# A change to a kernel

A Trainium2 kernel in raw Bass. Each change is traced through the code before it is run; then its result is given, and at the end why.

## The inputs

From the reference program:

~~~python
D_MODEL = 1024
BATCH = 1
SEQ = 256
DEPTH = 2
N_MIXERS = 4
N_PER_MIXER = tuple((DEPTH - m + N_MIXERS - 1) // N_MIXERS for m in range(N_MIXERS))
PLE_DIM = 256
ROPE_THETA = 10000.0
EPS = 1e-6
Q_BLOCK = 128
D_FF = (-((-8 * D_MODEL) // 3) + 255) // 256 * 256
GLA_HEADS = 4
GLA_DK = D_MODEL // 2
GLA_DV = D_MODEL
GLA_HK = GLA_DK // GLA_HEADS
GLA_HV = GLA_DV // GLA_HEADS
GLA_RANK = 16
GLA_TAU = 16.0
GLA_CHUNK = 64
GLA_IN = 2 * GLA_DK + 2 * GLA_DV + 2 * GLA_RANK
DIFF_HEAD_DIM = 64
DIFF_HEADS = D_MODEL // (2 * DIFF_HEAD_DIM)
DIFF_IN = 3 * D_MODEL
SSD_D_INNER = 2 * D_MODEL
SSD_HEAD_DIM = 64
SSD_HEADS = SSD_D_INNER // SSD_HEAD_DIM
SSD_GROUPS = 8
SSD_STATE = 128
SSD_CONV = 5
SSD_CHUNK = 128
SSD_CONV_DIM = SSD_D_INNER + 2 * SSD_GROUPS * SSD_STATE
SSD_IN = SSD_D_INNER + SSD_CONV_DIM + 2 * SSD_HEADS
DIL_PAIRS = ((128, 1), (512, 4), (2048, 16))
DIL_GROUPS = len(DIL_PAIRS)
DIL_HEADS = 16
DIL_HEAD_DIM = 64
DIL_WIDTH = DIL_HEADS * DIL_HEAD_DIM
def setup_inputs(seed=0):
    out = dict(first_inputs(seed))
    for name, value in second_inputs(seed + 1).items():
        if name != "x":
            out[name + "_2"] = value
    return out
def setup_inputs(seed=0):
    import zlib
    import numpy as np
    out = dict(_drawn_inputs(seed))
    spreads = {}
    factors = {'ple_norm': 4.369,
     'gla_b_gate_f': 8.0,
     'gla_b_gate_b': 8.0,
     'diff_lam_q1': 4.683,
     'diff_lam_k1': 6.922,
     'diff_lam_q2': 3.745,
     'diff_lam_k2': 6.36,
     'norm_g_2': 4.069,
     'q_norm_g_2': 8.0,
     'k_norm_g_2': 8.0}
    for name, (base, spread) in spreads.items():
        noise = np.random.default_rng([zlib.crc32(name.encode()), seed]).standard_normal(out[name].shape)
        drawn = base * np.exp(spread * noise) if base else spread * noise
        out[name] = jnp.asarray(drawn.astype(out[name].dtype))
    for name, factor in factors.items():
        out[name] = (out[name] * factor).astype(out[name].dtype)
    return out
~~~

## The kernel

This version passes the check below. Parts that the changes do not touch are left out, as marked.

~~~python
import math
from contextlib import ExitStack
import numpy as np
import concourse.bass as bass
from concourse import mybir
from concourse.alu_op_type import AluOpType as ALU
F32 = mybir.dt.float32
F32R = mybir.dt.float32r
U32 = mybir.dt.uint32
ACT = mybir.ActivationFunctionType
AXX = mybir.AxisListType.X
P = 128
SEQ, D = 256, 1024
TT = SEQ // P
KT = D // P
NW = 512
EPS = 1e-6
FF = (-((-8 * D) // 3) + 255) // 256 * 256
FKT = FF // P
FT = FF // 256
PLE = 256
HALF = D // 2
GLA_H, GLA_HK, GLA_HV, GLA_C, GLA_R = 4, 128, 256, 64, 16
GLA_K = GLA_H * GLA_HK
DF_H, DF_HD = 8, 64
LAMBDA_INIT = 0.8 - 0.6 * math.exp(-0.3)
MB_H, MB_HD = 16, 64
CONV_K = 3
IN, OUT = KT // 2, [KT // 4] * 4
LAYER = [IN] * FT + [FKT // 2] * 2 + [IN, 1] * 2
TILES = [1] + [IN] * 6 + [IN] * 2 + LAYER
GLA_IN, GLA_OUT, FFN_IN0 = 0, 7, 9
# ... lines 33 to 41 stand in the diff
TILES += [IN] * 8 + [IN] * 2
CV_OUT = CV_IN + 8
MB_IN = CV_OUT + 2
TILES += [IN] * 8 + OUT
MB_OUT = MB_IN + 8
END = [0]
for _n in TILES:
# ... lines 49 to 51 left out
AHEAD = 6
def plan(first, tiles, steps):
    base = END[first]
# ... lines 55 to 67 stand in the diff
    _steps.setdefault(_u, []).append(_step)
MB_PLAN = plan(MB_IN, 8, _steps)
MB_QK = (0, 1, 3, 4)
C_NORM, C_GLA, C_DF, C_QG, C_KG, C_CONV, N_COLS = 0, 64, 66, 67, 68, 69, 69 + KT * CONV_K
K_ID, K_TRI, K_MASK, K_COS, K_SIN, K_DIST, N_CONST = 0, 128, 384, 640, 768, 896, 896 + 384
R_GQ, R_GK, R_LAM, N_ROWS = 0, 128, 256, 512
T_BANKS = (4, 5, 6, 7)
class Count:
    def __init__(self, sem):
        self.sem, self.value, self.turn, self.rate = sem, {}, None, {}
    def up(self, name, by=1):
        self.value[name] = self.value.get(name, 0) + by
        return self.value[name]
    def wait(self, eng, name, value):
        if self.turn is not None:
            eng.wait_ge(self.sem(name), self.turn * self.rate[name] + value)
        elif value > 0:
            eng.wait_ge(self.sem(name), value)
    def enter(self, turn, rate):
        self.turn, self.rate, self.before = turn, rate, dict(self.value)
# ... lines 88 to 93 left out
def build(nc, stream, x, p, cols_d, rows_d, consts_d, wgate_d, out):
    ctx = ExitStack()
    with ctx:
        def sb(name, shape, dt=F32, scope=ctx):
            return scope.enter_context(nc.sbuf_tensor(name, shape, dt))
        sems = {}
        def sem(name):
            if name not in sems:
                sems[name] = ctx.enter_context(nc.semaphore(name))
            return sems[name]
        bank = [ctx.enter_context(nc.psum_tensor(f"bank{b}", [P, NW], F32)) for b in range(8)]
# ... lines 105 to 108 left out
        X = (sb("x_hi", [P, KT, SEQ], F32R), sb("x_lo", [P, KT, SEQ], F32R))
        Y = (sb("y_hi", [P, KT, SEQ], F32R), sb("y_lo", [P, KT, SEQ], F32R))
        PT = (sb("p_hi", [P, 2, SEQ], F32R), sb("p_lo", [P, 2, SEQ], F32R))
        p_tok = sb("p_tok", [P, 2, TT, PLE])
        cols = sb("cols", [P, N_COLS])
# ... lines 114 to 119 left out
        neg_half = sb("neg_half", [P, 16])
        rstd_q = sb("rstd_q", [P, TT])
        ident = consts[:, K_ID:K_ID + P]
# ... lines 123 to 127 left out
        qkT = sb("gla_qkT", [P, 2, GLA_H * SEQ], scope=s)
# ... lines 129 to 152 left out
        sig = sb("ple_gate", [P, TT, NW], scope=s)
        gated = sb("ple_gated", [P, TT, NW], scope=s)
        s.close()
# ... lines 156 to 173 stand in the diff
        cu = sb("cv_u", [P, 2, SEQ + CONV_K - 1], scope=s)
        cc = sb("cv_c", [P, 4, SEQ], scope=s)
        s.close()
        s = phase()
        mtok = sb("mb_tok", [P, 2, TT, NW], scope=s)
        msq = sb("mb_sq", [P, TT, NW], scope=s)
# ... lines 180 to 183 left out
        mss = sb("mb_ss", [P, 3, TT * 8], scope=s)
# ... lines 185 to 193 left out
        def layer(n):
            return (FFN_IN0, FFN_OUT0, PLE0) if n == 0 else (FFN_IN1, FFN_OUT1, PLE1)
        @block.sync
        def _(sp):
# ... lines 198 to 212 left out
            for half in range(2):
                sp.wait_ge(sem("h_new"), 28 + 2 * (half + 1))
                sp.dma_start(out.rearrange("(t p) d -> p t d", p=P)[:, :, half * HALF:(half + 1) * HALF],
                             h[:, :, half * HALF:(half + 1) * HALF]).then_inc(sem("out_done"), 16)
            sp.wait_ge(sem("out_done"), 32)
# ... lines 218 to 232 stand in the diff
                    .then_inc(sem("pool_step"), 1)
                c.wait(pool, "pool_step", c.up("pool_step"))
                power(ms[:, j, 0, :], ms[:, j, 1, :], rstd[:, j, :], TT, 1.0 / D).then_inc(sem("rstd"), 1)
            nc.gpsimd.memset(neg_half[:, :], -0.5).then_inc(sem("pool_step"), 1)
            c.wait(pool, "pool_step", c.up("pool_step"))
            row_norm(0)
            pool.wait_ge(sem("rstd"), 1)
            nc.gpsimd.tensor_scalar(rstd_q[:, :], rstd[:, 0, :], GLA_HK ** -0.5, None, ALU.mult)\
                .then_inc(sem("rstd_q"), 1)
            pool.wait_ge(sem("gla_sq"), TT * GLA_H)
# ... lines 243 to 255 stand in the diff
                pool.wait_ge(sem("mb_ss"), TT * (t + 1))
                power(mss[:, 0, :], mss[:, 1, :], mss[:, 2, :], TT * 8, 1.0 / MB_HD).then_inc(sem("mb_rstd"), 1)
        @block.scalar
        def _(act):
            c = Count(sem)
            pos = [0]
            A = nc.scalar.activation
            def split_to(end):
                for u in range(pos[0], min(end, UNITS)):
                    c.wait(act, f"raw{u % RAW}", 16 * (u // RAW + 1))
                    if u >= RING:
                        c.wait(act, "w_used", u - RING + 1)
                    w = 256 if u == 0 else 2 * NW
                    A(whi[:, u % RING, 0:w], raw[:, u % RAW, 0:w], ACT.Copy).then_inc(sem("w_hi"), 1)
                pos[0] = max(pos[0], min(end, UNITS))
            def lhs_hi(dst, gain, banks):
                for b in banks:
                    c.wait(act, "lhs_filled", c.up("lhs_filled"))
                    kt = 2 * (b - T_BANKS[0])
                    for k in range(2):
                        scale = 1.0 if gain is None else gain(kt + k)
                        last = A(dst[0][:, kt + k, :], bank[b][:, k * SEQ:(k + 1) * SEQ], ACT.Copy, scale=scale)
# ... lines 278 to 283 stand in the diff
                for t in range(TT):
                    c.wait(act, "stats", c.value.get("stats", 0))
                    A(junk[:, :], h[:, t, half * HALF:(half + 1) * HALF], ACT.Square,
                      accum_out=stats[:, j, half, t:t + 1]).then_inc(sem("stats"), 1)
                    c.up("stats")
            def next_lhs(j, dst, tile):
# ... lines 290 to 296 left out
            def evacuate(tile, j, dst, width, signal, func=ACT.Copy, scale=None):
                split_to(END[tile + 1] + AHEAD)
                act.wait_ge(sem("rstd"), j + 1)
                c.wait(act, "w_used", END[tile + 1])
                for t in range(TT):
                    A(dst(t), bank[2 * (tile % 2) + t][:, 0:width], func,
                      scale=(scale if scale is not None else rstd[:, j, :])[:, t:t + 1]).then_inc(sem(signal), 1)
# ... lines 304 to 339 left out
            for g in range(4):
                act.wait_ge(sem("gla_head"), 2 * (g // 2) + 2)
                for k in range(2):
                    c.wait(act, "gla_sq", c.value.get("gla_sq", 0))
                    hd = 2 * (g // 2) + k
                    A(junk[:, 0:GLA_HV], bank[2 * (g % 2) + g // 2][:, k * GLA_HV:(k + 1) * GLA_HV], ACT.Square,
                      accum_out=oss[:, 0, (g % 2) * GLA_H + hd:(g % 2) * GLA_H + hd + 1]).then_inc(sem("gla_sq"), 1)
                    c.up("gla_sq")
            lhs_hi(Y, lambda kt: cols[:, C_GLA + kt % 2:C_GLA + kt % 2 + 1], T_BANKS)
# ... lines 349 to 355 stand in the diff
                    for k in range(TT):
                        A(sg[:, (t - tin) % 2, k, :], bank[2 * (t % 2) + k][:, 0:256], ACT.Silu,
                          scale=rstd[:, j, k:k + 1]).then_inc(sem("ffn_silu"), 1)
# ... lines 359 to 383 left out
                for half in range(2):
# ... lines 385 to 392 left out
                    if half == 0:
                        split_to(END[t + 2] + 2 + AHEAD)
                        lhs_hi(Y if src is X else X, norm_gain(j + 1), (4, 5))
                        squares(j + 1, 0)
                split_to(END[tple + 4] + 1 + AHEAD)
# ... lines 398 to 458 stand in the diff
                c.wait(act, "w_used", END[t + 1])
                for k in range(TT):
                    A(cact[:, (t - CV_IN) % 2, k, 0, :], bank[2 * (t % 2) + k][:, 2 * P:3 * P], ACT.Copy,
                      scale=rstd[:, 6, k:k + 1])
                    A(cact[:, (t - CV_IN) % 2, k, 1, :], bank[2 * (t % 2) + k][:, 3 * P:4 * P], ACT.Silu,
                      scale=rstd[:, 6, k:k + 1]).then_inc(sem("cv_act"), 1)
# ... lines 465 to 483 left out
                        act.wait_ge(sem("mb_ss"), TT * m)
                    act.wait_ge(sem("mb_in"), TT * (t + 1))
                    for k in range(TT):
                        A(msq[:, k, :], mtok[:, m % 2, k, :], ACT.Square).then_inc(sem("mb_sq"), 1)
# ... lines 488 to 526 left out
        def _(dve):
# ... lines 528 to 530 left out
            def split_to(end):
                for u in range(pos[0], min(end, UNITS)):
                    c.wait(dve, "w_hi", u + 1)
                    w = 256 if u == 0 else 2 * NW
                    V.tensor_tensor(wlo[:, u % RING, 0:w], raw[:, u % RAW, 0:w],
                                    whi[:, u % RING, 0:w].bitcast(F32), ALU.subtract).then_inc(sem("w_lo"), 1)
                pos[0] = max(pos[0], min(end, UNITS))
# ... lines 538 to 544 left out
                            .then_inc(sem("lhs"), 1)
# ... lines 546 to 550 left out
                    last.then_inc(sem("lhs"), 1)
            def norm_gain(j):
                return lambda kt: cols[:, C_NORM + j * KT + kt:C_NORM + j * KT + kt + 1]
            def residual(tile, half):
                split_to(END[tile + 1] + AHEAD - 2)
                c.wait(dve, "w_used", END[tile + 1])
                for t in range(TT):
                    V.tensor_tensor(h[:, t, half * HALF:(half + 1) * HALF], h[:, t, half * HALF:(half + 1) * HALF],
                                    bank[2 * (tile % 2) + t][:, :], ALU.add).then_inc(sem("h_new"), 1)
            def mixer_out(tile, j, dst):
                residual(tile, 0)
                split_to(END[tile + 1] + 2 + AHEAD)
# ... lines 563 to 568 stand in the diff
            V.memset(zT[32:33, :], 1.0).then_inc(sem("gla_ones"), 1)
            split_to(END[2] + AHEAD)
            dve.wait_ge(sem("gla_zT_filled"), 1)
            V.tensor_copy(zT[0:32, :], bank[4][0:32, 0:SEQ]).then_inc(sem("gla_zT"), 1)
            split_to(END[3] + AHEAD)
            for g in range(4):
                dve.wait_ge(sem("gla_ln"), g + 1)
                V.scalar_tensor_tensor(la[:, g % 2, (g // 2) * GLA_K:(g // 2 + 1) * GLA_K], bank[T_BANKS[g]][:, :],
                                       0.0, gtmp[:, g, :], ALU.min, ALU.subtract).then_inc(sem("gla_la"), 1)
# ... lines 578 to 641 left out
                def product(t):
                    split_to(END[t + 1] + AHEAD)
                    for k in range(TT):
                        c.wait(dve, "ffn_silu", c.up("ffn_silu"))
                        V.scalar_tensor_tensor(mid[:, (t - tin) % 2, k, :], bank[2 * (t % 2) + k][:, 256:512],
                                               rstd[:, j, k:k + 1], sg[:, (t - tin) % 2, k, :],
                                               ALU.mult, ALU.mult).then_inc(sem("ffn_mid"), 1)
# ... lines 649 to 692 left out
                                        gated[:, k, :], ALU.add).then_inc(sem("h_new"), 1)
# ... lines 694 to 700 left out
            for w in range(2):
                for m in range(2):
# ... lines 703 to 707 left out
                    V.tensor_tensor(rot[:, w, 1, :, lo + HD2:hi], sin[:, :, HD2:DF_HD],
                                    g[:, 0:HD2].unsqueeze(1).to_broadcast([P, TT, HD2]), ALU.mult)\
                        .then_inc(sem("df_rot"), 1)
            lrow = rows[:, R_LAM:R_LAM + 4 * DF_HD].rearrange("p (a b e) -> p a b e", a=2, b=2)
            V.tensor_tensor(do[:, 0, 0:2 * DF_HD].rearrange("p (a e) -> p a e", a=2),
                            lrow[:, :, 0, :], lrow[:, :, 1, :], ALU.mult).then_inc(sem("df_lam"), 1)
# ... lines 714 to 720 stand in the diff
                                    AXX, ALU.add).then_inc(sem(sig_ss), 1)
            def head_unit(t, tok, ss, sig_rstd, signal):
                dve.wait_ge(sem(sig_rstd), t + 1)
                for k in range(TT):
# ... lines 725 to 743 stand in the diff
                                                   sn[:, m, u, :].unsqueeze(1).to_broadcast([P, 4, HD2]), ALU.mult)
                    last.then_inc(sem("df_swap"), 1)
                    dve.wait_ge(sem("df_swap"), TT * t + k + 1)
# ... lines 747 to 806 stand in the diff
                split_to(END[t + 1] + AHEAD)
                for k in range(TT):
                    c.wait(dve, "cv_act", c.up("cv_act"))
                    for m in range(2):
                        src = bank[2 * (t % 2) + k][:, (1 - m) * P:(2 - m) * P]
# ... lines 812 to 821 left out
                def step(ins):
                    ins.then_inc(sem("cv_step"), 1)
                    c.wait(dve, "cv_step", c.up("cv_step"))
# ... lines 825 to 878 left out
            def mb_y(g):
                dve.wait_ge(sem("mb_o"), 2 * (g + 1))
                dve.wait_ge(sem("mb_in"), TT * (7 + g))
                V.tensor_tensor(mz[:, :, g * NW:(g + 1) * NW], mz[:, :, g * NW:(g + 1) * NW],
                                mo[:, :, g * NW:(g + 1) * NW], ALU.mult).then_inc(sem("mb_y"), 1)
# ... lines 884 to 890 stand in the diff
                    mb_max(arg)
                elif step == "av" and arg % 4 == 3:
                    mb_o(arg)
# ... lines 894 to 901 left out
        def _(pe):
            c = Count(sem)
            T = nc.tensor
            free = {}
            def claim(b):
                if b in free:
                    c.wait(pe, *free[b])
            def product(tile, lhs, signal, kt0=0, need=None, hooks=(), width=NW, by=1, beside=None, part=None):
                pair = 2 * (tile % 2)
                hooks = dict(hooks)
                n = TILES[tile]
                for k in range(n):
                    if beside is not None:
                        beside(END[tile] + k)
                    if k in hooks:
                        hooks[k]()
                    if k == 0 and part != 1:
                        claim(pair)
                        claim(pair + 1)
                    if need is not None and need[k] is not None:
                        c.wait(pe, *need[k])
                    u = END[tile] + k
                    c.wait(pe, "w_lo", u + 1)
                    each = 2 if width == NW else KT
                    for t in range(TT):
                        for kk in range(each):
                            kt = kt0 + 2 * k + kk
# ... lines 929 to 938 left out
            def lhs_T(src, banks):
                need = []
                for b in banks:
                    claim(b)
                    for k in range(2):
                        for t in range(TT):
                            kt = 2 * (b - T_BANKS[0]) + k
# ... lines 946 to 949 left out
                    need.append(free[b])
                return need
# ... lines 952 to 962 stand in the diff
                product(tile + 1, lhs, signal, hooks=[(2, lambda: got.extend(h_T(0, version)))])
                return got
            pe.wait_ge(sem("consts_in"), 16)
            pe.wait_ge(sem("x_in"), 16)
            need = lhs_T(h, T_BANKS)
# ... lines 968 to 1137 left out
                c.up("h_new", 4)
                return half1
            half = ffn(0, X, got)
# ... lines 1141 to 1205 stand in the diff
                claim(b)
                for m in range(2):
                    for tt in range(TT):
# ... lines 1209 to 1292 left out
def _units(w, tiles):
    k = w.shape[0]
    return np.concatenate([w[:, t].reshape(k // 256, 2, P, NW).transpose(0, 2, 1, 3).reshape(k // 256, P, 2 * NW)
                           for t in tiles])
def _plain(n):
    return [slice(t, t + NW) for t in range(0, n, NW)]
def _ordered(width, *tiles):
    return [slice(t * width, (t + 1) * width) for t in tiles]
def _parts(w):
    return np.concatenate([_units(w[k:k + HALF], _plain(D)) for k in (0, HALF)])
# ... lines 1303 to 1309 left out
    up = same & (i[:, None] <= i[None, :])
    down = same & (i[:, None] >= i[None, :])
    strict = same & (i[:, None] > i[None, :])
    half = DF_HD // 2
# ... lines 1314 to 1322 left out
def kernel(**inputs):
# ... lines 1324 to 1330 left out
    def layer(n):
        gate, proj = _units(a["ple_w_gate"][n], _plain(D)), _units(a["ple_w_proj"][n], _plain(D))
        return [_units(a["ffn_w_in"][n], _grouped(2 * FF, 2, 256)), _units(a["ffn_w_out"][n], _plain(D)),
# ... lines 1334 to 1340 stand in the diff
             a["ple_norm"][1], a["norm_g_2"][0], a["norm_g_2"][1]]
    cols = np.concatenate(
        [g.reshape(-1, P).T for g in norms + [a["gla_g_out"][0], a["diff_g_sub"][0]]]
# ... lines 1344 to 1360 left out
~~~

## The check

Each version is built for the chip and then run in the instruction-level simulator with its race detector on. The run must end, and the outputs must be finite and agree with the reference within bounds. A version can fail by a data race, a semaphore race, a deadlock, NaN or inf, wrong values, a read of memory that it has not written, or a refusal by the build. The simulator fills memory that was never written with NaN and refuses most reads of bytes that still belong to an earlier tile.

## Change 1, to the kernel above

~~~diff
--- before.py
+++ after.py
@@ -33,9 +33,9 @@
 FFN_OUT0 = FFN_IN0 + FT
 PLE0 = FFN_OUT0 + 2
 DF_IN = PLE0 + 4
-TILES += [IN] * 6 + [IN] * 2 + LAYER
+TILES += [IN] * 6 + OUT + LAYER
 DF_OUT = DF_IN + 6
-FFN_IN1 = DF_OUT + 2
+FFN_IN1 = DF_OUT + 4
 FFN_OUT1 = FFN_IN1 + FT
 PLE1 = FFN_OUT1 + 2
 CV_IN = PLE1 + 4
@@ -55,13 +55,31 @@
     found = [(base + u, 1, n, step, arg) for u, row in steps.items() for n, (step, arg) in enumerate(row)]
     found += [(END[first + t + 1], 2, 0, "tile", t) for t in range(tiles)]
     return [(u, step, arg) for u, _, _, step, arg in sorted(found, key=lambda x: x[:3])]
+_steps = {1: [("second", 0)], 17: [], 18: []}
+for _n, _u in enumerate(((5, 6, 8), (8, 10, 13), (13, 15, 17), (18, 16, 18))):
+    for _step, _at in zip(("sums", "rope", "qkT"), _u):
+        _steps.setdefault(_at, []).append((_step, _n))
+_steps.setdefault(21, []).extend([("av", _h) for _h in range(4)] + [("osq", 0)])
+_steps.setdefault(25, [])
+for _h in range(DF_H):
+    _u = 14 + _h if _h < 4 else 15 + _h
+    for _step, _at in (("scores", _u), ("soft", _u + 1), ("aT", _u + 2)):
+        _steps.setdefault(_at, []).append((_step, _h))
+_steps.setdefault(22, []).append(("osums", 0))
+_steps.setdefault(23, []).append(("norm", 0))
+_steps.setdefault(24, []).append(("half", 0))
+_steps[25].extend([("av", _h) for _h in range(4, DF_H)] + [("osq", 1)])
+_steps.setdefault(26, []).append(("osums", 1))
+_steps.setdefault(27, []).append(("norm", 1))
+_steps.setdefault(28, []).append(("half", 1))
+DF_PLAN = plan(DF_IN, 6, _steps)
 _steps = {1: [("second", 0)]}
 for _h in range(MB_H):
     _u = 12 + _h if _h < 8 else 16 + _h
     _pT = _u + (3 if _h < 12 else 2)
     for _step, _at in (("scores", _u), ("exp", _u + 1), ("pT", _pT), ("av", _pT + (2 if _h < 14 else 1))):
         _steps.setdefault(_at, []).append((_step, _h))
-for _n, _u in enumerate(((4, 6, 7), (8, 10, 11), (17, 19, 20), (20, 22, 23))):
+for _n, _u in enumerate(((4, 6, 8), (8, 10, 12), (17, 19, 20), (20, 22, 23))):
     for _step, _at in zip(("sums", "unit", "qkT"), _u):
         _steps.setdefault(_at, []).append((_step, _n))
 for _u, _step in ((29, ("z", 0)), (31, ("half", 0)), (34, ("z", 1)), (35, ("half", 1))):
@@ -156,18 +174,18 @@
         s = phase()
         dtok = sb("df_tok", [P, 2, TT, NW], scope=s)
         dsq = sb("df_sq", [P, TT, NW], scope=s)
-        dm2 = sb("df_m2", [P, TT, NW], scope=s)
+        dp = sb("df_p", [P, 2, 2, TT, SEQ], scope=s)
+        daT = sb("df_aT", [P, 4, NW], scope=s)
+        dm2 = sb("df_m2", [P, NW], scope=s)
         dT = sb("df_qkT", [P, 2, DF_H, SEQ], scope=s)
         dv = sb("df_v", [P, TT, D], scope=s)
         do = sb("df_o", [P, TT, D], scope=s)
         rot = sb("df_rot", [P, 2, 2, TT, P], scope=s)
         dss = sb("df_ss", [P, 3, TT * 8], scope=s)
-        dstat = sb("df_stat", [P, 2, 16], scope=s)
+        dqr = sb("df_q_rstd", [P, 2, TT * 8], scope=s)
+        dstat = sb("df_stat", [P, DF_H, 16], scope=s)
         lam = sb("df_lam", [P, 8], scope=s)
         s.close()
-        dp = dtok[:, :, :, :].rearrange("p a t n -> p (a t n)").rearrange("p (b c q k) -> p b c q k", b=2, c=2, q=TT)
-        da = dsq[:, :, :].rearrange("p b (q k) -> p b q k", q=TT)
-        daT = dm2
         s = phase()
         cact = sb("cv_act", [P, 2, TT, 2, P], scope=s)
         cprod = sb("cv_prod", [P, 2, TT, 2, P], scope=s)
@@ -218,15 +236,12 @@
         @block.gpsimd
         def _(pool):
             c = Count(sem)
-            def power(src, mean, dst, n, scale, gain=None):
-                nc.gpsimd.tensor_scalar(mean, src, scale, EPS, ALU.mult, ALU.add).then_inc(sem("pool_step"), 1)
+            def step(ins):
+                ins.then_inc(sem("pool_step"), 1)
                 c.wait(pool, "pool_step", c.up("pool_step"))
-                last = nc.gpsimd.tensor_tensor(dst, mean, neg_half[:, 0:n], ALU.pow)
-                if gain is not None:
-                    last.then_inc(sem("pool_step"), 1)
-                    c.wait(pool, "pool_step", c.up("pool_step"))
-                    last = nc.gpsimd.tensor_scalar(dst, dst, gain, None, ALU.mult)
-                return last
+            def power(src, mean, dst, n, scale, eps=EPS):
+                step(nc.gpsimd.tensor_scalar(mean, src, scale, eps, ALU.mult, ALU.add))
+                return nc.gpsimd.tensor_tensor(dst, mean, neg_half[:, 0:n], ALU.pow)
             def row_norm(j):
                 pool.wait_ge(sem("stats"), 4 * (j + 1))
                 nc.gpsimd.tensor_tensor(ms[:, j, 0, :], stats[:, j, 0, :], stats[:, j, 1, :], ALU.add)\
@@ -243,13 +258,23 @@
             power(oss[:, 0, :], oss[:, 1, :], oss[:, 2, :], TT * GLA_H, 1.0 / GLA_HV).then_inc(sem("gla_rstd"), 1)
             for j in (1, 2, 3):
                 row_norm(j)
-            for t in range(4):
-                pool.wait_ge(sem("df_ss"), TT * (t + 1))
-                power(dss[:, 0, :], dss[:, 1, :], dss[:, 2, :], TT * 8, 1.0 / DF_HD).then_inc(sem("df_rstd"), 1)
+            for m in range(4):
+                pool.wait_ge(sem("df_ss"), TT * (m + 1))
+                dst, by = (dqr[:, m // 3, :], DF_HD ** 0.5) if m in (0, 3) else (dss[:, 2, :], 1.0)
+                power(dss[:, 0, :], dss[:, 1, :], dst, TT * 8, by * by / DF_HD, by * by * EPS)\
+                    .then_inc(sem("df_rstd"), 1)
             for g in range(2):
+                r0 = dstat[:, 4 * g:4 * g + 4, 12:14].rearrange("p a q -> p q a")
+                view = [dss[:, n, 0:8].rearrange("p (q a) -> p q a", q=TT) for n in range(3)]
+                pool.wait_ge(sem("df_recip"), 2 * 4 * (g + 1))
+                if g:
+                    pool.wait_ge(sem("df_y"), 1)
+                step(nc.gpsimd.tensor_tensor(view[1], r0, r0, ALU.mult))
                 pool.wait_ge(sem("df_oss"), TT * (g + 1))
-                power(dss[:, 0, 0:8], dss[:, 1, 0:8], dss[:, 2, 0:8], 8, 1.0 / (2 * DF_HD), 1.0 - LAMBDA_INIT)\
-                    .then_inc(sem("df_orstd"), 1)
+                step(nc.gpsimd.tensor_tensor(view[0], view[0], view[1], ALU.mult))
+                by = 1.0 / (1.0 - LAMBDA_INIT)
+                step(power(dss[:, 0, 0:8], dss[:, 1, 0:8], dss[:, 2, 0:8], 8, by * by / (2 * DF_HD), by * by * EPS))
+                nc.gpsimd.tensor_tensor(view[2], view[2], r0, ALU.mult).then_inc(sem("df_orstd"), 1)
             for j in (4, 5, 6, 7):
                 row_norm(j)
             for t in range(4):
@@ -278,6 +303,13 @@
                     last.then_inc(sem("lhs_hi"), 1)
             def norm_gain(j):
                 return lambda kt: cols[:, C_NORM + j * KT + kt:C_NORM + j * KT + kt + 1]
+            def mixer_lhs(j, dst, out):
+                split_to(END[out + 4] - 1 + AHEAD + 1)
+                lhs_hi(dst, norm_gain(j), (4, 5))
+                squares(j, 0)
+                split_to(END[out + 4] + 1 + AHEAD)
+                lhs_hi(dst, norm_gain(j), (6, 7))
+                squares(j, 1)
             def squares(j, half):
                 if j:
                     act.wait_ge(sem("h_new"), 4 * (j - 1) + 2 * (half + 1))
@@ -349,7 +381,10 @@
             def ffn(n, src):
                 tin, tout, tple = layer(n)
                 j = 3 * n + 1
-                next_lhs(j, src, tin - 2)
+                if n == 0:
+                    next_lhs(j, src, tin - 2)
+                else:
+                    mixer_lhs(j, src, tin - 4)
                 def tile(t):
                     split_to(END[t + 1] + AHEAD)
                     c.wait(act, "w_used", END[t + 1])
@@ -398,61 +433,68 @@
                 lhs_hi(Y if src is X else X, norm_gain(j + 1), (6, 7))
                 squares(j + 1, 1)
             ffn(0, X)
-            for t in range(6):
-                dst = (lambda k, t=t: dtok[:, t % 2, k, :]) if t < 4 else \
-                    (lambda k, t=t: dv[:, k, (t - 4) * NW:(t - 3) * NW])
-                split_to(END[DF_IN + t] + 1 + AHEAD)
-                if 2 <= t < 4:
+            def df_tile(t):
+                if t >= 4:
+                    evacuate(DF_IN + t, 3, lambda k: dv[:, k, (t - 4) * NW:(t - 3) * NW], NW, "df_in")
+                    return
+                if t >= 2:
                     act.wait_ge(sem("df_T_filled"), 2 * (t - 1))
-                if t >= 2:
-                    for b in range(2):
-                        g = 2 * (t - 2) + b
-                        act.wait_ge(sem("df_T_filled"), g + 1)
-                        hd = 4 * ((t - 2) % 2) + 2 * b
-                        A(dT[:, (t - 2) // 2, hd:hd + 2, :],
-                          bank[T_BANKS[g % 4]][:, :].rearrange("p (a s) -> p a s", a=2), ACT.Copy)\
-                            .then_inc(sem("df_T"), 1)
-                evacuate(DF_IN + t, 3, dst, NW, "df_in")
-                if t < 4:
-                    if t:
-                        act.wait_ge(sem("df_ss"), TT * t)
-                    act.wait_ge(sem("df_in"), TT * (t + 1))
-                    for k in range(TT):
-                        A(dsq[:, k, :], dtok[:, t % 2, k, :], ACT.Square).then_inc(sem("df_sq"), 1)
+                evacuate(DF_IN + t, 3, lambda k: dtok[:, t % 2, k, :], NW, "df_in")
+                if t:
+                    act.wait_ge(sem("df_ss"), TT * t)
+                act.wait_ge(sem("df_in"), TT * (t + 1))
+                for k in range(TT):
+                    A(dsq[:, k, :], dtok[:, t % 2, k, :], ACT.Square).then_inc(sem("df_sq"), 1)
+            def df_qkT(t):
+                for b in range(2):
+                    act.wait_ge(sem("df_T_filled"), 2 * t + b + 1)
+                    hd = 4 * (t // 2) + 2 * b
+                    A(dT[:, (0, 1, 1, 0)[t], hd:hd + 2, :], bank[6 + b][:, :].rearrange("p (a s) -> p a s", a=2),
+                      ACT.Copy).then_inc(sem("df_T"), 1)
             def df_exp(hd):
-                act.wait_ge(sem("df_max"), 3 * (hd + 1))
                 if hd >= 2:
-                    act.wait_ge(sem("df_a"), 2 * (hd - 1))
+                    act.wait_ge(sem("df_aT_filled"), hd - 1)
                 for m in range(2):
+                    act.wait_ge(sem("df_max"), 4 * hd + 2 * (m + 1))
                     for q in range(TT):
-                        A(dp[:, hd % 2, m, q, :], bank[T_BANKS[2 * (hd % 2) + m]][:, q * SEQ:(q + 1) * SEQ], ACT.Exp,
-                          scale=DF_HD ** -0.5, bias=dstat[:, hd % 2, 4 + 2 * m + q:5 + 2 * m + q],
-                          accum_out=dstat[:, hd % 2, 8 + 2 * m + q:9 + 2 * m + q]).then_inc(sem("df_exp"), 1)
+                        col = q * 8 + 2 * (hd % 4) + m
+                        A(dp[:, hd % 2, m, q, :], bank[4 + m][:, q * SEQ:(q + 1) * SEQ], ACT.Exp,
+                          scale=dqr[:, hd // 4, col:col + 1], bias=dstat[:, hd, 4 + 2 * m + q:5 + 2 * m + q],
+                          accum_out=dstat[:, hd, 8 + 2 * m + q:9 + 2 * m + q]).then_inc(sem("df_exp"), 1)
             def df_copy(hd):
                 act.wait_ge(sem("df_aT_filled"), hd + 1)
-                if hd >= 2:
-                    act.wait_ge(sem("df_av"), hd - 1)
-                A(daT[:, hd % 2, :], bank[hd % 2][:, :], ACT.Copy).then_inc(sem("df_aT"), 1)
-            act.wait_ge(sem("df_lam"), 2)
-            A(lam[:, 2:4], lam[:, 0:2], ACT.Exp).then_inc(sem("df_lamexp"), 1)
-            df_exp(0)
-            for hd in range(DF_H):
-                if hd + 1 < DF_H:
-                    df_exp(hd + 1)
-                df_copy(hd)
-                if hd % 4 == 3:
-                    act.wait_ge(sem("df_av"), hd + 1)
-                    g = hd // 4
-                    for q in range(TT):
-                        A(do[:, q, g * NW:(g + 1) * NW], bank[2 + q][:, :], ACT.Copy).then_inc(sem("df_o"), 1)
-            for g in range(2):
-                act.wait_ge(sem("df_a"), 2 * DF_H)
-                act.wait_ge(sem("df_o"), TT * (g + 1))
+                if hd >= 4:
+                    act.wait_ge(sem("df_av"), hd - 3)
+                A(daT[:, hd % 4, :], bank[6][:, :], ACT.Copy).then_inc(sem("df_aT"), 1)
+            def df_out(hd):
+                act.wait_ge(sem("df_av"), hd + 1)
+                A(do[:, :, (hd - 1) * P:(hd + 1) * P], bank[7 - hd // 2 % 2][:, :].rearrange("p (q n) -> p q n", q=TT),
+                  ACT.Copy).then_inc(sem("df_o"), 1)
+            def df_osq(g):
+                act.wait_ge(sem("df_ss"), TT * 4)
+                act.wait_ge(sem("df_o"), 2 * (g + 1))
                 if g:
                     act.wait_ge(sem("df_oss"), TT * g)
                 for q in range(TT):
                     A(dsq[:, q, :], do[:, q, g * NW:(g + 1) * NW], ACT.Square).then_inc(sem("df_osq"), 1)
-            lhs_hi(X, lambda kt: cols[:, C_DF:C_DF + 1], T_BANKS)
+            act.wait_ge(sem("df_lam"), 2)
+            A(lam[:, 2:4], lam[:, 0:2], ACT.Exp).then_inc(sem("df_lamexp"), 1)
+            for u, step, arg in DF_PLAN:
+                split_to(u + AHEAD + 1)
+                if step == "tile":
+                    df_tile(arg)
+                elif step == "qkT":
+                    df_qkT(arg)
+                elif step == "scores":
+                    df_exp(arg)
+                elif step == "aT":
+                    df_copy(arg)
+                elif step == "av" and arg % 2 == 1:
+                    df_out(arg)
+                elif step == "osq":
+                    df_osq(arg)
+                elif step == "half":
+                    lhs_hi(X, lambda kt: cols[:, C_DF:C_DF + 1], (4, 5) if arg == 0 else (6, 7))
             ffn(1, Y)
             def conv_tile(t):
                 split_to(END[t + 1] + AHEAD)
@@ -563,6 +605,13 @@
                 lhs_lo(dst, norm_gain(j), (4, 5))
                 residual(tile + 1, 1)
                 split_to(END[tile + 2] + 1 + AHEAD)
+                lhs_lo(dst, norm_gain(j), (6, 7))
+            def parts_out(out, j, dst):
+                residual(out + 2, 0)
+                split_to(END[out + 4] - 1 + AHEAD)
+                lhs_lo(dst, norm_gain(j), (4, 5))
+                residual(out + 3, 1)
+                split_to(END[out + 4] + 1 + AHEAD)
                 lhs_lo(dst, norm_gain(j), (6, 7))
             dve.wait_ge(sem("cols_in"), 16)
             lhs_lo(X, norm_gain(0), T_BANKS)
@@ -714,7 +763,9 @@
             dve.wait_ge(sem("df_lam"), 1)
             V.tensor_reduce(lam[:, 0:2], do[:, 0, 0:2 * DF_HD].rearrange("p (a e) -> p a e", a=2), AXX, ALU.add)\
                 .then_inc(sem("df_lam"), 1)
-            def head_sums(t, sq, ss, sig_sq, sig_ss):
+            def head_sums(t, sq, ss, sig_sq, sig_ss, sig_rstd):
+                if t:
+                    dve.wait_ge(sem(sig_rstd), t)
                 dve.wait_ge(sem(sig_sq), TT * (t + 1))
                 for k in range(TT):
                     V.tensor_reduce(ss[:, 0, k * 8:(k + 1) * 8], sq[:, k, :].rearrange("p (a e) -> p a e", a=8),
@@ -725,19 +776,19 @@
                     x3 = tok[:, t % 2, k, :].rearrange("p (a e) -> p a e", a=8)
                     V.tensor_tensor(x3, x3, ss[:, 2, k * 8:(k + 1) * 8].unsqueeze(2).to_broadcast([P, 8, NW // 8]),
                                     ALU.mult).then_inc(sem(signal), 1)
-            dve.wait_ge(sem("df_rot"), 4)
-            for t in range(4):
-                split_to(END[DF_IN + t + 1] + AHEAD)
-                head_sums(t, dsq, dss, "df_sq", "df_ss")
-                split_to(END[DF_IN + t + 1] + AHEAD + 1)
-                head_unit(t, dtok, dss, "df_rstd", "df_unit")
-                w = t // 2
+            def df_rope(t):
+                w = (0, 1, 1, 0)[t]
+                if w:
+                    head_unit(t, dtok, dss, "df_rstd", "df_unit")
+                else:
+                    dve.wait_ge(sem("df_sq"), TT * (t + 1))
                 for k in range(TT):
                     xt = dtok[:, t % 2, k, :]
                     x4 = xt.rearrange("p (a u e) -> p a u e", a=8, u=2)
-                    m4 = dm2[:, k, :].rearrange("p (a u e) -> p a u e", a=8, u=2)
+                    m4 = dm2[:, :].rearrange("p (a u e) -> p a u e", a=8, u=2)
                     sn = rot[:, w, 1, k, :].rearrange("p (m u e) -> p m u e", m=2, u=2)
-                    dve.wait_ge(sem("df_unit"), TT * t + k + 1)
+                    if w:
+                        dve.wait_ge(sem("df_unit"), TT * (t - 1) + k + 1)
                     for u in range(2):
                         for m in range(2):
                             last = V.tensor_tensor(m4[:, m:8:2, u, :], x4[:, m:8:2, 1 - u, :],
@@ -747,60 +798,71 @@
                     V.tensor_tensor(xt.rearrange("p (a e) -> p a e", a=4), xt.rearrange("p (a e) -> p a e", a=4),
                                     rot[:, w, 0, k, :].unsqueeze(1).to_broadcast([P, 4, P]), ALU.mult)\
                         .then_inc(sem("df_cos"), 1)
-                for k in range(TT):
                     dve.wait_ge(sem("df_cos"), TT * t + k + 1)
-                    V.tensor_tensor(dtok[:, t % 2, k, :], dtok[:, t % 2, k, :], dm2[:, k, :], ALU.add)\
-                        .then_inc(sem("df_rope"), 1)
-            split_to(END[DF_IN + 6] + AHEAD - 2)
-            dve.wait_ge(sem("df_lamexp"), 1)
-            V.tensor_tensor(lam[:, 4:5], lam[:, 3:4], lam[:, 2:3], ALU.subtract).then_inc(sem("df_lam"), 1)
-            dve.wait_ge(sem("df_lam"), 3)
-            V.tensor_scalar(lam[:, 5:6], lam[:, 4:5], LAMBDA_INIT, None, ALU.subtract).then_inc(sem("df_lam"), 1)
-            dve.wait_ge(sem("df_lam"), 4)
+                    V.tensor_tensor(xt, xt, dm2[:, :], ALU.add).then_inc(sem("df_rope"), 1)
+                    dve.wait_ge(sem("df_rope"), TT * t + k + 1)
+            def df_lambda():
+                dve.wait_ge(sem("df_lamexp"), 1)
+                V.tensor_tensor(lam[:, 4:5], lam[:, 3:4], lam[:, 2:3], ALU.subtract).then_inc(sem("df_lam"), 1)
+                dve.wait_ge(sem("df_lam"), 3)
+                V.tensor_scalar(lam[:, 5:6], lam[:, 4:5], LAMBDA_INIT, None, ALU.subtract).then_inc(sem("df_lam"), 1)
+                dve.wait_ge(sem("df_lam"), 4)
             def df_max(hd):
-                stt = dstat[:, hd % 2, :]
-                if hd >= 2:
-                    dve.wait_ge(sem("df_recip"), 2 * (hd - 1))
+                stt = dstat[:, hd, :]
+                factors = dqr[:, hd // 4, :].rearrange("p (q a m) -> p q a m", q=TT, a=4)
+                if hd % 4 == 0:
+                    dve.wait_ge(sem("df_rstd"), (1, 4)[hd // 4])
                 for m in range(2):
                     dve.wait_ge(sem("df_scores"), 2 * hd + m + 1)
-                    V.tensor_reduce(stt[:, 2 * m:2 * m + 2],
-                                    bank[T_BANKS[2 * (hd % 2) + m]][:, :].rearrange("p (q k) -> p q k", q=TT),
+                    V.tensor_reduce(stt[:, 2 * m:2 * m + 2], bank[4 + m][:, :].rearrange("p (q k) -> p q k", q=TT),
                                     AXX, ALU.max).then_inc(sem("df_max"), 1)
-                dve.wait_ge(sem("df_max"), 3 * hd + 2)
-                V.tensor_scalar(stt[:, 4:8], stt[:, 0:4], -DF_HD ** -0.5, None, ALU.mult).then_inc(sem("df_max"), 1)
-            def df_a(hd):
-                stt = dstat[:, hd % 2, :]
+                    dve.wait_ge(sem("df_max"), 4 * hd + 2 * m + 1)
+                    V.scalar_tensor_tensor(stt[:, 4 + 2 * m:6 + 2 * m], stt[:, 2 * m:2 * m + 2], -1.0,
+                                           factors[:, :, hd % 4, m], ALU.mult, ALU.mult).then_inc(sem("df_max"), 1)
+            def df_soft(hd):
+                stt = dstat[:, hd, :]
                 dve.wait_ge(sem("df_exp"), 4 * (hd + 1))
                 V.reciprocal(stt[:, 12:16], stt[:, 8:12]).then_inc(sem("df_recip"), 1)
                 dve.wait_ge(sem("df_recip"), 2 * hd + 1)
-                V.tensor_scalar(stt[:, 0:2], stt[:, 14:16], lam[:, 5:6], None, ALU.mult).then_inc(sem("df_recip"), 1)
+                V.scalar_tensor_tensor(stt[:, 0:2], stt[:, 14:16], lam[:, 5:6], stt[:, 8:10], ALU.mult, ALU.mult)\
+                    .then_inc(sem("df_recip"), 1)
                 dve.wait_ge(sem("df_recip"), 2 * hd + 2)
                 for q in range(TT):
-                    V.tensor_scalar(dp[:, hd % 2, 1, q, :], dp[:, hd % 2, 1, q, :], stt[:, q:q + 1], None, ALU.mult)\
-                        .then_inc(sem("df_p1"), 1)
-                if hd >= 2:
-                    dve.wait_ge(sem("df_aT_filled"), hd - 1)
-                for q in range(TT):
-                    dve.wait_ge(sem("df_p1"), TT * hd + q + 1)
-                    V.scalar_tensor_tensor(da[:, hd % 2, q, :], dp[:, hd % 2, 0, q, :], stt[:, 12 + q:13 + q],
-                                           dp[:, hd % 2, 1, q, :], ALU.mult, ALU.add).then_inc(sem("df_a"), 1)
-            df_max(0)
-            for hd in range(DF_H):
-                if hd + 1 < DF_H:
-                    df_max(hd + 1)
-                df_a(hd)
-            for g in range(2):
+                    V.scalar_tensor_tensor(dp[:, hd % 2, 0, q, :], dp[:, hd % 2, 1, q, :], stt[:, q:q + 1],
+                                           dp[:, hd % 2, 0, q, :], ALU.mult, ALU.add).then_inc(sem("df_a"), 1)
+            def df_osums(g):
                 dve.wait_ge(sem("df_osq"), TT * (g + 1))
+                dve.wait_ge(sem("df_rstd"), 4)
+                if g:
+                    dve.wait_ge(sem("df_orstd"), g)
                 for q in range(TT):
                     V.tensor_reduce(dss[:, 0, q * 4:(q + 1) * 4], dsq[:, q, :].rearrange("p (a e) -> p a e", a=4),
                                     AXX, ALU.add).then_inc(sem("df_oss"), 1)
+            def df_y(g):
                 dve.wait_ge(sem("df_orstd"), g + 1)
-                for q in range(TT):
-                    o3 = do[:, q, g * NW:(g + 1) * NW].rearrange("p (a e) -> p a e", a=4)
-                    V.tensor_tensor(o3, o3, dss[:, 2, q * 4:(q + 1) * 4].unsqueeze(2).to_broadcast([P, 4, P]),
-                                    ALU.mult).then_inc(sem("df_y"), 1)
-            lhs_lo(X, lambda kt: cols[:, C_DF:C_DF + 1], T_BANKS)
-            mixer_out(DF_OUT, 4, Y)
+                o4 = do[:, :, g * NW:(g + 1) * NW].rearrange("p q (a e) -> p q a e", a=4)
+                f4 = dss[:, 2, 0:8].rearrange("p (q a) -> p q a", q=TT)
+                V.tensor_tensor(o4, o4, f4.unsqueeze(3).to_broadcast([P, TT, 4, P]), ALU.mult)\
+                    .then_inc(sem("df_y"), 1)
+            dve.wait_ge(sem("df_rot"), 4)
+            df_lambda()
+            for u, step, arg in DF_PLAN:
+                split_to(u + AHEAD)
+                if step == "sums":
+                    head_sums(arg, dsq, dss, "df_sq", "df_ss", "df_rstd")
+                elif step == "rope":
+                    df_rope(arg)
+                elif step == "scores":
+                    df_max(arg)
+                elif step == "soft":
+                    df_soft(arg)
+                elif step == "osums":
+                    df_osums(arg)
+                elif step == "norm":
+                    df_y(arg)
+                elif step == "half":
+                    lhs_lo(X, lambda kt: cols[:, C_DF:C_DF + 1], (4, 5) if arg == 0 else (6, 7))
+            parts_out(DF_OUT, 4, Y)
             ffn(1, Y)
             V.memset(cu[:, :, 0:CONV_K - 1], 0.0).then_inc(sem("cv_pad"), 1)
             def conv_product(t):
@@ -884,7 +946,7 @@
             for u, step, arg in MB_PLAN:
                 split_to(u + AHEAD)
                 if step == "sums":
-                    head_sums(arg, msq, mss, "mb_sq", "mb_ss")
+                    head_sums(arg, msq, mss, "mb_sq", "mb_ss", "mb_rstd")
                 elif step == "unit":
                     head_unit(arg, mtok, mss, "mb_rstd", "mb_unit")
                 elif step == "scores":
@@ -952,11 +1014,14 @@
             def h_T(half, version):
                 pe.wait_ge(sem("h_new"), 4 * (version - 1) + 2 * (half + 1))
                 return lhs_T(h, (4, 5) if half == 0 else (6, 7))
-            def parts(tile, lhs, need, beside):
+            def parts(tile, lhs, need, beside, version=None):
+                got = []
                 for part in range(2):
                     for t in range(2):
+                        hooks = [(1, lambda: got.extend(h_T(0, version)))] if version and part == t == 1 else ()
                         product(tile + 2 * part + t, lhs, "h_new" if part else None, kt0=4 * part, part=part,
-                                need=need[2 * part:] if t == 0 else None, beside=beside)
+                                need=need[2 * part:] if t == 0 else None, beside=beside, hooks=hooks)
+                return got
             def chained(tile, lhs, signal, version, need=None, hooks=()):
                 got = []
                 product(tile, lhs, signal, need=need, hooks=hooks)
@@ -1141,65 +1206,70 @@
             def df_T(t):
                 pe.wait_ge(sem("df_rope"), TT * (t + 1))
                 for b in range(2):
-                    g = 2 * t + b
-                    claim(T_BANKS[g % 4])
+                    claim(6 + b)
                     for k in range(2):
                         for tt in range(TT):
-                            last = T.transpose(bank[T_BANKS[g % 4]][:, k * SEQ + tt * P:k * SEQ + (tt + 1) * P],
+                            last = T.transpose(bank[6 + b][:, k * SEQ + tt * P:k * SEQ + (tt + 1) * P],
                                                dtok[:, t % 2, tt, (2 * b + k) * P:(2 * b + k + 1) * P], ident)
                     last.then_inc(sem("df_T_filled"), 1)
-                    free[T_BANKS[g % 4]] = ("df_T", g + 1)
-            more = list(half) + [None, None]
-            def df_second():
-                more[2:4] = h_T(1, 3)
-            product(DF_IN, Y, "df_in", need=more, hooks=[(1, df_second)])
-            product(DF_IN + 1, Y, "df_in")
-            for t in range(2, 6):
-                product(DF_IN + t, Y, "df_in", hooks=[(1, lambda t=t: df_T(t - 2))])
+                    free[6 + b] = ("df_T", 2 * t + b + 1)
             def df_scores(hd):
+                if hd % 4 == 0:
+                    pe.wait_ge(sem("df_T"), 4 * (hd // 4 + 1))
                 for m in range(2):
-                    b = T_BANKS[2 * (hd % 2) + m]
-                    claim(b)
+                    claim(4 + m)
                     r = slice(m * DF_HD, (m + 1) * DF_HD)
                     for q in range(TT):
-                        last = T.matmul(bank[b][:, q * SEQ:(q + 1) * SEQ], dT[r, 0, hd, q * P:(q + 1) * P],
+                        last = T.matmul(bank[4 + m][:, q * SEQ:(q + 1) * SEQ], dT[r, 0, hd, q * P:(q + 1) * P],
                                         dT[r, 1, hd, :], start=True, stop=True)
                     last.then_inc(sem("df_scores"), 1)
-                    free[b] = ("df_exp", 4 * hd + 2 * (m + 1))
+                    free[4 + m] = ("df_exp", 4 * hd + 2 * (m + 1))
             def df_aT(hd):
                 pe.wait_ge(sem("df_a"), TT * (hd + 1))
-                claim(hd % 2)
+                claim(6)
                 for k in range(TT):
                     for q in range(TT):
-                        last = T.transpose(bank[hd % 2][:, k * SEQ + q * P:k * SEQ + (q + 1) * P],
-                                           da[:, hd % 2, q, k * P:(k + 1) * P], ident)
+                        last = T.transpose(bank[6][:, k * SEQ + q * P:k * SEQ + (q + 1) * P],
+                                           dp[:, hd % 2, 0, q, k * P:(k + 1) * P], ident)
                 last.then_inc(sem("df_aT_filled"), 1)
-                free[hd % 2] = ("df_aT", hd + 1)
+                free[6] = ("df_aT", hd + 1)
             def df_av(hd):
                 pe.wait_ge(sem("df_aT"), hd + 1)
+                b = 7 - hd // 2 % 2
+                if hd % 4 == 0:
+                    pe.wait_ge(sem("df_in"), TT * (5 + hd // 4))
+                if hd % 2 == 0:
+                    claim(b)
                 for q in range(TT):
-                    if hd % 4 == 0:
-                        claim(2 + q)
                     for k in range(TT):
-                        last = T.matmul(bank[2 + q][:, (hd % 4) * P:(hd % 4 + 1) * P],
-                                        daT[:, hd % 2, k * SEQ + q * P:k * SEQ + (q + 1) * P],
+                        last = T.matmul(bank[b][:, q * SEQ + (hd % 2) * P:q * SEQ + (hd % 2 + 1) * P],
+                                        daT[:, hd % 4, k * SEQ + q * P:k * SEQ + (q + 1) * P],
                                         dv[:, k, hd * P:(hd + 1) * P], start=k == 0, stop=k == TT - 1)
-                    if hd % 4 == 3:
-                        free[2 + q] = ("df_o", TT * (hd // 4) + q + 1)
                 last.then_inc(sem("df_av"), 1)
-            pe.wait_ge(sem("df_T"), 8)
-            pe.wait_ge(sem("df_in"), 12)
-            df_scores(0)
-            df_scores(1)
-            for hd in range(DF_H):
-                df_aT(hd)
-                if hd + 2 < DF_H:
-                    df_scores(hd + 2)
-                df_av(hd)
-            pe.wait_ge(sem("df_y"), 4)
-            need = lhs_T(do, T_BANKS)
-            got = chained(DF_OUT, X, "h_new", 4, need=need)
-            half = ffn(1, Y, got)
+                if hd % 2 == 1:
+                    free[b] = ("df_o", hd // 2 + 1)
+            df_half0, df_halves = list(half) + [None, None], [None] * 4
+            def df_beside(u):
+                for at, step, arg in DF_PLAN:
+                    if at != u:
+                        continue
+                    if step == "second":
+                        df_half0[2:4] = h_T(1, 3)
+                    elif step == "qkT":
+                        df_T(arg)
+                    elif step == "scores":
+                        df_scores(arg)
+                    elif step == "aT":
+                        df_aT(arg)
+                    elif step == "av":
+                        df_av(arg)
+                    elif step == "half":
+                        pe.wait_ge(sem("df_y"), arg + 1)
+                        df_halves[2 * arg:2 * arg + 2] = lhs_T(do, (4, 5) if arg == 0 else (6, 7))
+            product(DF_IN, Y, "df_in", need=df_half0, beside=df_beside)
+            for t in range(1, 6):
+                product(DF_IN + t, Y, "df_in", beside=df_beside)
+            half = ffn(1, Y, parts(DF_OUT, X, df_halves, df_beside, 4))
             def cv_T(t):
                 b = T_BANKS[(t - CV_IN) % 2]
                 c.wait(pe, "cv_prod", TT * (t - CV_IN + 1))
@@ -1334,7 +1404,7 @@
                 gate[:KT // 2], proj[:1], gate[KT // 2:], proj[1:]]
     stream = np.concatenate(
         [first, _units(gla, _plain(3 * D)), _units(a["gla_w_out"][0], _plain(D))] + layer(0)
-        + [_units(a["diff_w_in"][0], _plain(3 * D)), _units(a["diff_w_out"][0], _plain(D))] + layer(1)
+        + [_units(a["diff_w_in"][0], _ordered(NW, 0, 2, 3, 1, 4, 5)), _parts(a["diff_w_out"][0])] + layer(1)
         + [_units(a["conv_w_in_2"][0], _grouped(4 * D, 4, P)), _units(a["conv_w_out_2"][0], _plain(D)),
            _units(a["attn_w_in_2"][0], _ordered(NW, 0, 2, 4, 1, 3, 5, 6, 7)), _parts(a["attn_w_out_2"][0])])
     norms = [a["norm_mix"][0], a["norm_ffn"][0], a["ple_norm"][0], a["norm_mix"][1], a["norm_ffn"][1],
~~~

### Trace

1. Hunks, in order.
- TILES: the DF out projection becomes four tiles of 2 units, and FFN_IN1 shifts by 2.
- New DF_PLAN; the MB_PLAN qkT times move from 7 and 11 to 8 and 12.
- Buffers: dp and a four-slot daT get their own storage; dm2 shrinks; dqr is new; dstat has a slot per head.
- Pool: `power` takes eps; dqr gets folded factors; the output rstd is multiplied by r0.
- ScalarE: `mixer_lhs`, and the DF loop is driven by DF_PLAN (banks 4, 5 for scores; 6, 7 for qkT, aT and av).
- VectorE: `parts_out`, `head_sums` with an rstd wait, `df_rope`, `df_max`, `df_soft`, `df_osums`, `df_y`, and a plan loop.
- TensorE: `parts` gains version and hooks; `df_beside` drives the DF steps.
- Host: diff_w_in tiles reordered 0,2,3,1,4,5; diff_w_out cut by `_parts`.

2. Tile constants. IN = 4 and OUT = [2, 2, 2, 2], so relative to END[DF_IN] the six in tiles cover units 0..23 and the out tiles 24..31. Tile t's "tile" entry lies at 4(t+1), with key (u, 2, 0). Steps have key (u, 1, n), so they come before a tile entry of equal u. FFN_IN1 = DF_OUT + 4 agrees.

3. Host order. Tiles are q0, k0, k1, q1, v0, v1. `(0, 1, 1, 0)[t]` gives q, k, k, q, and `hd = 4 * (t // 2) + 2 * b` gives heads 0..3 for t = 0, 1 and 4..7 for t = 2, 3. These match.

4. Folded math. For m = 0 and 3, by = 8 and power gives (64·ss/64 + 64·EPS)^-0.5 = rstd/8, the softmax scale times rstd. `df_soft` forms p0 + p1·(lam·r1·s0), and r0 multiplies at the end through view[2]. Pool multiplies ss by r0² before the norm. With the by² factor in eps this is consistent. EPS replaces nothing else.

5. The plan by hand. The appends for n = 0..3 come first, then those for the heads:
- 13: qkT1, sums2
- 14: scores0
- 15: rope2, soft0, scores1
- 16: rope3, aT0, soft1, scores2; then tile 3 with key (16, 2)
- 17: qkT2, aT1, soft2, scores3
- 18: sums3, qkT3, aT2, soft3
- 19: aT3, scores4

The row `(18, 16, 18)` puts rope3 at 16, before tile 3 in the sorted order.

6. Units up to 15. ScalarE at 14 runs df_exp(0), waiting df_max 2 and 4. VectorE's df_max(0) at 14 supplies them after df_rstd 1. TensorE's scores0 waits df_T 4, met by qkT0 and qkT1. At 15 VectorE runs rope2 (df_rstd 3, from sums2 at 13), then soft0 (df_exp 4), then df_max(1), which brings df_max to 8. ScalarE's df_exp(1) waits 6 and 8. This stretch drains.

7. Unit 16 on VectorE. The first entry is rope3. In `df_rope(3)`, w = 0, so it executes `dve.wait_ge(sem("df_sq"), TT * (t + 1))`, that is df_sq >= 8. Tiles 0, 1 and 2 give 6 increments. The last two come from `A(dsq[:, k, :], dtok[:, t % 2, k, :], ACT.Square).then_inc(sem("df_sq"), 1)` in df_tile(3). Does ScalarE reach df_tile(3) on its own?

8. Unit 16 on ScalarE. aT0 comes first: df_copy(0) waits df_aT_filled 1. TensorE's aT0 at 16 waits df_a 2, set by soft0, so this passes. soft1 means nothing to ScalarE. Then scores2: df_exp(2) waits `df_aT_filled` 1, met, and then `act.wait_ge(sem("df_max"), 4 * hd + 2 * (m + 1))` = 10. Heads 0 and 1 give 8. Increments 9 and 10 come only from VectorE's df_max(2), the "scores" entry with n = 3 at unit 16, behind rope3 on the same queue.

9. The cycle. VectorE is held at rope3 until df_sq is 8. ScalarE would give that in tile 3, which it issues after df_exp(2). df_exp(2) is held until df_max is 10, which VectorE issues after rope3. Each engine's stream takes its waits in program order, and no third engine increments df_sq or df_max. `split_to` only issues weight splits and cannot move tile 3 earlier. TensorE does scores2 and finishes unit 16 on splits already made. At 17, qkT2 needs df_rope 6, which rope2 gave, so it can fill banks 6 and 7. aT1 then waits df_a 4 from soft1, also behind rope3. Everything stops, whatever the timing.

10. Is the same pattern harmless elsewhere? In MB_PLAN, sums0 at 4 waits for tile 0's squares, also keyed (4, 2). No ScalarE step sits at 4 before that tile, so VectorE simply waits. The DF case differs because scores2 stands between.

11. Later: the out projection. `parts` evaluates `need=need[2 * part:]` at the call, a copy of df_halves. half0 is at 24, the first unit of part 0, and half1 at 28, the first unit of part 1. Both run inside `product`, after the slice was taken, so the copy holds only None. w_lo does not cover it, since VectorE's splits up to unit 29 precede its lhs_lo. MB calls its halves at 31 and 35, before the slices at 32 and 36. This is an unordered read of X, but it lies at unit 24 or later.

12. Remaining places, briefly. av banks alternate 7, 6, 7, 6, with claims on df_o. av0 needs df_in 10, from tile 4 at 20. daT's four slots are guarded by df_av hd-3. Pool reads r0 after df_recip 8 or 16. Operands on Pool are all SBUF, and `df_max` reads PSUM through one tensor input. Nothing here comes before unit 16.

13. Weighing. The cycle at unit 16 is met on every schedule and keeps TensorE from reaching unit 24, so the unordered X read should never execute. The forecast is a hang between VectorE at rope3 (df_sq 8) and ScalarE at df_exp(2) (df_max 10).

Verdict before the run: it deadlocks (chance of passing: 3 in 100).

### Result

The version deadlocked.

~~~text
DeadlockException: Deadlock detected!
simulate(): machine quiescent with 28 timeline(s) still parked — deadlock:
  core 0 I-161: parked on SemWait { wait: SyncWait { sync_type: semaphore, id: 119, ant_name: Some("df_ss"), wait_mode: sem_ge_imm, wait_value: Some(8), wait_reg: None }, receive_overhead_ns: 35 }
  core 0 I-2480: parked on SemWait { wait: SyncWait { sync_type: semaphore, id: 152, ant_name: Some("df_sq"), wait_mode: sem_ge_imm, wait_value: Some(8), wait_reg: None }, receive_overhead_ns: 7 }
[cut]
~~~

## Trying a fix

Step 9 holds: `df_sq` 8 is VectorE's wait in rope3, and `df_ss` 8 is likely Pool's. rope3 can be put behind scores2 and tile 3, at 17. Steps 5 and 11 lead to two more repairs: `need` must be sliced after `beside`, and MB's qkT1 must precede scores0.

~~~diff
--- before.py
+++ after.py
@@ -57,5 +57,5 @@
     return [(u, step, arg) for u, _, _, step, arg in sorted(found, key=lambda x: x[:3])]
 _steps = {1: [("second", 0)], 17: [], 18: []}
-for _n, _u in enumerate(((5, 6, 8), (8, 10, 13), (13, 15, 17), (18, 16, 18))):
+for _n, _u in enumerate(((5, 6, 8), (8, 10, 13), (13, 15, 17), (18, 17, 18))):
     for _step, _at in zip(("sums", "rope", "qkT"), _u):
         _steps.setdefault(_at, []).append((_step, _n))
@@ -80,5 +80,5 @@
     for _step, _at in (("scores", _u), ("exp", _u + 1), ("pT", _pT), ("av", _pT + (2 if _h < 14 else 1))):
         _steps.setdefault(_at, []).append((_step, _h))
-for _n, _u in enumerate(((4, 6, 8), (8, 10, 12), (17, 19, 20), (20, 22, 23))):
+for _n, _u in enumerate(((4, 6, 8), (8, 10, 11), (17, 19, 20), (20, 22, 23))):
     for _step, _at in zip(("sums", "unit", "qkT"), _u):
         _steps.setdefault(_at, []).append((_step, _n))
@@ -1020,6 +1020,9 @@
                     for t in range(2):
                         hooks = [(1, lambda: got.extend(h_T(0, version)))] if version and part == t == 1 else ()
+                        wants = [] if t == 0 else None
+                        if t == 0:
+                            hooks = [(0, lambda: wants.extend(need[2 * part:]))]
                         product(tile + 2 * part + t, lhs, "h_new" if part else None, kt0=4 * part, part=part,
-                                need=need[2 * part:] if t == 0 else None, beside=beside, hooks=hooks)
+                                need=wants, beside=beside, hooks=hooks)
                 return got
             def chained(tile, lhs, signal, version, need=None, hooks=()):
~~~

At 17 rope3 follows df_max(2), so ScalarE can finish df_exp(2) and tile 3; qkT3 at 18 still follows rope3. The hook at k = 0 runs after `beside` and before `need[k]` is read, so the waits on X are kept. MB's qkT1 at 11 stands before scores0, as it did in the passing version. Left-out MB code and the untested second half of the DF plan are the remaining risk. Chance of passing: 77 in 100.

The patched version failed with a data race.

~~~text
RaceCondition: Single-core race (core 0)
WRITE(df_ss) without proper synchronization with prior op READ(df_ss) which is Pool instruction #29, but this WRITE is only synchronized with Pool instructions through #28.
Prior Instruction I-163 :  PL TensorTensor wait:S[pool_step]>=14 out=[dt.float32@df_q_rstd_set+16:[[32, 128], [1, 16]]] in=[dt.float32@df_ss_set+16:[[48, 128], [1, 16]], dt.float32@neg_half_set:[[16, 128], [1, 16]]] op=AluOpType.pow  update:S[df_rstd]++1
Current Instruction I-165 :  PL TensorTensor wait:S[df_recip]>=8 out=[dt.float32@df_ss_set+16:[[48, 128], [1, 8]]] in=[dt.float32@df_stat_set+12:[[128, 128], [1, 2], [16, 4]], dt.float32@df_stat_set+12:[[128, 128], [1, 2], [16, 4]]] op=AluOpType.mult  update:S[pool_step]++1
~~~

### A second try, on top of the first

The first fault is gone: the run passes the deadlock, and a second fault that it hid shows. Pool's fourth df power (m = 3) ends in the pow I-163, which reads `dss[:, 1, :]` and raises `df_rstd` to 4. The next Pool write, I-165, is the g = 0 square into `view[1]`, the same `df_ss` bytes. It waits only for `df_recip` 8. Heads 0 to 3 give that after `df_rstd` 1, so it does not count the pow, instruction #29. Change 1 set it off by placing the square before the `df_oss` wait, which `df_osums` orders after `df_rstd` 4. As long as the g = 0 square writes these bytes, a repair must supply completion of the pow before that square. A wait for `df_rstd` 4 names it exactly. For g = 1 the `df_y` wait already orders the last product.

~~~diff
--- before.py
+++ after.py
@@ -267,4 +267,5 @@
                 r0 = dstat[:, 4 * g:4 * g + 4, 12:14].rearrange("p a q -> p q a")
                 view = [dss[:, n, 0:8].rearrange("p (q a) -> p q a", q=TT) for n in range(3)]
+                pool.wait_ge(sem("df_rstd"), 4)
                 pool.wait_ge(sem("df_recip"), 2 * 4 * (g + 1))
                 if g:
~~~

The wait covers I-163 itself, so its read of `dss[:, 1, :]` ends before the square writes there. All four increments come from earlier Pool instructions, which depend on nothing later, so no cycle arises. The other reuses of `dss` are ordered by `df_rstd`, `df_orstd` and `df_y`. A further fault may still stand in the output stages, the new parts hooks or left-out code. Chance of passing: 80 in 100.

The patched version passed the check.

The run shows that the patched version passes the check. It proves neither the parts hook nor the MB move alone, and the patched version was not run on a chip. The `df_rstd` 4 wait cures the race, giving up overlap of fourth pow and first square. Rope 3 starts a unit later. VectorE's rope 2 has waited for `df_rstd` 3 before heads 0 to 3 give `df_recip` 8, which still leaves the fourth pow uncounted. The list of what orders the other reuses of `dss` is too short: the pow of m = 2 may overwrite `dss[:, 2, :]` because `df_ss` 6 comes after rope 1's waits on `df_unit`, and the output norm's later Pool steps rest on `df_oss`. MB "must precede" guesses at left-out lines.

## Why change 1 failed

The rules come from the code: each engine issues its stream in order, and a wait needs an increment that does not itself lie behind that wait. Before the change, fixed loops finished all the rotations before the first score maximum.

The second rule, as the race detector applies it: a write must be ordered after the earlier read of its bytes, on one engine too, and a count protects only if it implies that read's end. Before, the `df_oss` wait came first, behind VectorE's last wait on the head factors.

A chip would hang on the first fault too: these are real semaphore waits that nothing satisfies.

The trace in hindsight. The forecast was right. Steps 7 to 9 decided it, with the order taken from step 5. Three clauses of step 12 are inexact, without effect on the verdict: `df_max` does come before unit 16, at units 14 and 15; of the four claims in `df_av` only the one for head 4 is on `df_o` (head 0 claims on `df_T`, heads 2 and 6 on `df_aT`); and its look at Pool covers the read of r0 but not the square's write, where the second fault stood.

Step 11's fault is in the code, but no run reached it unpatched: the first try mended it together with the plan row. The runs neither confirm nor refute it. The patched version fills the list after `beside` and before `need[k]` is read. No deciding step rested on left-out lines.

To carry over. When several engines walk one sorted plan, write out the order of steps that share a unit, and for each wait check that its increment does not stand behind a step that needs something later in the waiter's own queue. When a write is moved ahead of a wait, check what else that wait had ordered.
